# A change to a kernel

A Trainium2 kernel in raw Bass. Each change is traced through the code before it is run; then its result is given, and at the end why.

## The inputs

From the reference program:

~~~python
D_MODEL = 1024
BATCH = 1
SEQ = 512
DEPTH = 2
HEAD_DIM = 64
FOX_HEADS = 8
NSA_HEADS = 8
NSA_KV_HEADS = 2
NSA_GROUP = NSA_HEADS // NSA_KV_HEADS
CMP_BLOCK = 32
CMP_STRIDE = 16
CMP_HIDDEN = 4 * HEAD_DIM
SEL_BLOCK = 64
SEL_TOPK = 16
WINDOW = 512
Q_BLOCK = 128
ROPE_THETA = 500000.0
ROPE_DIM = HEAD_DIM // 4
D_FF = 4 * D_MODEL
RMS_EPS = 1e-6
FORGET_BIAS_INIT = 3.0
FORCE_SCORE = 1e6
NEG_BIG = -1e30
FOX_W = FOX_HEADS * HEAD_DIM
NSA_W = NSA_HEADS * HEAD_DIM
KV_W = NSA_KV_HEADS * HEAD_DIM
SPLITS = (FOX_W, FOX_W, FOX_W, FOX_HEADS, NSA_W, 6 * KV_W, 3 * NSA_HEADS, D_MODEL, D_MODEL)
D_IN = sum(SPLITS)
GRID_W = 64
ROPE_THETA_2 = 10000.0
EPS = 1e-6
PLE_DIM = 256
MLA_HEADS = 8
MLA_Q_LORA = 256
MLA_KV_LORA = 128
MLA_NOPE = 64
MLA_ROPE = 32
MLA_V = 64
GLA_HEADS = 4
GLA_DK = 64
GLA_DV = 128
GLA_GATE_RANK = 16
GLA_GATE_NORM = 16.0
GLA_CHUNK = 64
GQA_HEADS = 16
GQA_KV_HEADS = 4
GQA_HEAD_DIM = 64
N_EXPERTS = 16
EC_CAPACITY_FACTOR = 2
EXPERT_FF = 1024
def setup_inputs(seed=0):
    out = dict(first_inputs(seed))
    for name, value in second_inputs(seed + 1).items():
        if name != "x":
            out[name + "_2"] = value
    return out
def setup_inputs(seed=0):
    import zlib
    import numpy as np
    out = dict(_drawn_inputs(seed))
    spreads = {}
    factors = {'norm_mix': 5.205,
     'b_forget': 3.276,
     'cmp_pos': 8.0,
     'cmp_b1': 8.0,
     'cmp_b2': 6.051,
     'norm_mlp': 3.282,
     'mla_q_norm_2': 8.0,
     'mla_kv_norm_2': 8.0,
     'gla_gate_b_fwd_2': 8.0,
     'gla_gate_w_bwd_2': 3.178,
     'gla_gate_b_bwd_2': 8.0,
     'gla_norm_2': 8.0,
     'gqa_q_norm_2': 8.0,
     'gqa_k_norm_2': 8.0,
     'ple_gate_b_2': 8.0}
    for name, (base, spread) in spreads.items():
        noise = np.random.default_rng([zlib.crc32(name.encode()), seed]).standard_normal(out[name].shape)
        drawn = base * np.exp(spread * noise) if base else spread * noise
        out[name] = __import__('jax').numpy.asarray(drawn.astype(out[name].dtype))
    for name, factor in factors.items():
        out[name] = (out[name] * factor).astype(out[name].dtype)
    return out
~~~

## The kernel

This version passes the check below. Parts that the changes do not touch are left out, as marked.

~~~python
from contextlib import ExitStack, contextmanager
import itertools
import numpy as np
import concourse.bass as bass
from concourse import mybir
F32 = mybir.dt.float32
F32R = mybir.dt.float32r
U32 = mybir.dt.uint32
ALU = mybir.AluOpType
ACT = mybir.ActivationFunctionType
AX = mybir.AxisListType
P = 128
T = 512
TT = T // P
D = 1024
DC = D // P
BANK = 512
NB = 8
RING = 4
SLOT = 2048
SPLITS = 2
EPS = 1e-6
NEG = -1e30
HD = 64
DEPTH = 2
LEAD = -1
H1 = 8
LO = 32
COL_QA, COL_KA, COL_VA, COL_F, COL_QB = 0, 512, 1024, 1536, 1544
# ... lines 30 to 34 left out
CMP_HID = 256
ALPHA = (2.0 * DEPTH) ** 0.25
NE = 16
# ... lines 38 to 43 left out
def sbuf(nc, name, shape, dt):
    return nc.sbuf_tensor(f"{name}_{next(SERIAL)}", shape, dt)
# ... lines 46 to 48 left out
    def __init__(self, eng, sem, base=0):
        self.eng, self.sem, self.n = eng, sem, base
# ... lines 51 to 70 left out
def stage(nc, label, names, clear=()):
    bank = SEMS.banks[SEMS.now]
    SEMS["now"] ^= 1
    sems = dict(zip(names.split(), bank, strict=False))
    assert len(sems) == len(names.split())
    with nc.Block() as block:
        @block.sync
        def _(sp):
            for run in runs_of(SEMS.used):
                sp.sem_clear(run)
        yield block, Names(**sems)
    SEMS["used"] = list(sems.values()) + list(clear)
# ... lines 83 to 101 left out
    def prefetch(self, eng, tiles, n=RING):
# ... lines 103 to 107 left out
def out(rows, cols, mm, a=None, v=None, behind=0, run=None, bank=None, first=True, final=True, needs=None):
# ... lines 109 to 111 left out
def flips(C, src, dst, n=DC, halves=False):
    return Names(C=C, src=src, dst=dst, n=n, rms=None, halves=halves)
# ... lines 114 to 117 left out
    return Names(C=C, src=lambda i, j: rows[:, i, j * P:(j + 1) * P], dst=h, n=DC,
                 halves=False, rms=Names(gain=gain))
def beside(names, sp, pe, act, dve, pool, sp_after=()):
    return Names(names=names, sp=sp, pe=pe, act=act, dve=dve, pool=pool, sp_after=dict(sp_after))
IDLE_PASSES = 12
def gemm(nc, label, ps, ring, tiles, pre=0, nxt=(), lead=None, also=(), side=None, banks=NB, kept=None, begun=False, carry=None):
# ... lines 124 to 133 left out
        marks = pair(nc, ctx, f"{label}_m", [P, n_w - len(whole)]) if len(whole) < n_w else None
# ... lines 135 to 143 left out
        last = [sum(len(os) for os in outs_of[:n + 1]) for n in range(len(tiles))]
        landed, per_slot = [], [0] * RING
# ... lines 146 to 150 left out
        first = tiles[0].kc if n_w and not tiles[0].raw else 1
        assert not (begun and lead)
        parts = 0 if begun else min(4, first)
# ... lines 154 to 160 left out
        bank = [k % banks if o.bank is None else o.bank for k, o in enumerate(outs)]
        before = [max((j for j in range(k) if bank[j] == bank[k] and (outs[j].a or outs[j].v)), default=None) for k in range(len(outs))]
# ... lines 163 to 338 left out
    return out(rows, T, [m for j, k in enumerate(ks) for m in products(w[:, j, c0:c0 + rows], acts[:, k, :])], **evac)
def tm(w, acts, i, c0, cols, ks, **evac):
    return out(P, cols, [m for j, k in enumerate(ks) for m in products(acts[:, k, i * P:(i + 1) * P], w[:, j, c0:c0 + cols])], **evac)
def to(dst, eng, scale=1.0, func=ACT.Copy):
# ... lines 343 to 345 left out
def split_into(nc, label, jobs):
    with stage(nc, label, "hi_done done") as (block, s):
        @block.scalar
        def _(act):
            for src, dst, scale in jobs:
                act.activation(dst.hi, src, ACT.Copy, scale=1.0 if scale is None else scale).then_inc(s.hi_done, 1)
# ... lines 352 to 381 left out
                    dve.tensor_copy(dst, ps[:, n % NB, :]).then_inc(s.evac_v, 1)
# ... lines 383 to 389 stand in the diff
        return {"causal": (i + 1) * P, "full": T}[kind]
    def first_q(kb):
        return kb * P if kind == "causal" else 0
# ... lines 393 to 400 stand in the diff
    def bank_of(g):
        return O_BANK + (chunks_done[g] - closes(g)) % 2
    pieces = [1 if c and (g == 0 or closes(g - 1)) else 0 for g, c in enumerate(gr.cmp for gr in groups)]
    mixed_by = [sum(TT + p for p in pieces[:g + 1]) for g in range(len(groups))]
    BEGIN_PARTS = 4
    def begin_part(step):
        q = [(n + 1) * nu // (BEGIN_PARTS + 1) for n in range(BEGIN_PARTS)].index(step)
        return slice(q * SLOT // BEGIN_PARTS, (q + 1) * SLOT // BEGIN_PARTS), q + 1
    begin_at = [(n + 1) * nu // (BEGIN_PARTS + 1) for n in range(BEGIN_PARTS)] if begin else []
    last_group = len(groups) - 1 if begin else len(groups)
    begin_ready = ring.sets[ring.now][0]
    with ExitStack() as ctx:
        def sb(name, shape):
            return ctx.enter_context(sbuf(nc, f"{label}_{name}", shape, F32))
# ... lines 415 to 420 left out
        top, total, inv = (sb(n, [P, 8, 2]) for n in ("top", "total", "inv"))
# ... lines 422 to 428 left out
        with stage(nc, label, names) as (block, s):
            def landing(g, i):
# ... lines 431 to 441 stand in the diff
            @block.tensor
            def _(pe):
                def scores(u):
                    g, i = units[u]
                    n = keys(i)
                    if u >= 2:
                        pe.wait_ge(s.exped, 2 * (u - 1))
                    banks = [ps[:, S_BANK + 2 * (u % 2) + a, :] for a in range(2)]
                    more = []
# ... lines 451 to 461 stand in the diff
                    if cmp and u == 0:
                        pe.wait_ge(s.sel_made, 1)
                    for j, (a, lhsT, rhs, lo, hi) in enumerate(more):
                        mm = pe.matmul(banks[a][:, lo:hi], lhsT, rhs, start=False, stop=(j >= len(more) - 2))
                    mm.then_inc(s.scored, 1)
                def flip(u):
# ... lines 468 to 473 left out
                    for a in range(2):
                        for kb in range(n // P):
                            mm = pe.transpose(flat[:, a * n + kb * P:a * n + (kb + 1) * P], probs[:, u % (LAG + 1), a, kb * P:(kb + 1) * P], C.ident[:, :])
                    mm.then_inc(s.flipped, 1)
# ... lines 478 to 484 stand in the diff
                            pe.wait_ge(s.o_done, chunks_done[g] - closes(g) - 1)
                        if pieces[g]:
                            r = groups[g].cmp
                            for a in range(2):
# ... lines 489 to 494 stand in the diff
                    mm.then_inc(s.mixed, 1)
# ... lines 496 to 527 left out
            def _(act):
                def exponentials(u):
                    g, i = units[u]
                    n = keys(i)
                    act.wait_ge(s.maxed, u + 1)
                    if u > LAG:
                        act.wait_ge(s.flipped, u - LAG)
                    if u >= 8:
                        act.wait_ge(s.inverse, u - 7)
# ... lines 537 to 543 stand in the diff
                        return
                    act.wait_ge(s.flipped, u + 1)
                    if g >= sets:
                        act.wait_ge(s.mixed, mixed_by[g - 1] - (TT - 1 - i) if kind == "causal" else mixed_by[g - 2])
                    act.activation(*landing(g, i), ACT.Copy).then_inc(s.copied_a, 1)
                def keep(g):
                    if closes(g) and g < last_group:
                        act.wait_ge(s.mixed, mixed_by[g])
                        act.activation(oT.hi[:, groups[g].chunk, :], ps[:, bank_of(g), :], ACT.Copy).then_inc(s.o_hi, 1)
                for step in range(nu + LAG + 2 + TT):
# ... lines 554 to 561 left out
                    if step in begin_at:
                        cols, q = begin_part(step)
                        act.wait_ge(begin_ready, 16)
                        act.activation(begin.hi[:, cols], ring.slots[:, 0, cols], ACT.Copy).then_inc(s.begun_hi, 1)
# ... lines 566 to 571 left out
            def _(pool):
                for u in range(nu):
                    if cmp and u == C_SCORES + 2:
# ... lines 575 to 577 left out
                        pool.tensor_tensor(v, v, c_small[:, 1, :].unsqueeze(2).broadcast_to(shape), ALU.mult).then_inc(s.c_normed, 1)
                    g, i = units[u]
                    n = keys(i)
                    pool.wait_ge(s.inverse, u + 1)
                    for a in range(2):
                        p = probs[:, u % (LAG + 1), a, 0:n]
                        gate = groups[g].gate(a, i) if groups[g].gate else C.ones[:, 0:1]
# ... lines 585 to 587 left out
            def _(dve):
                def peaks(u):
# ... lines 590 to 595 stand in the diff
                        dve.wait_ge(s.peaked, u + 1)
                        peak = dve.tensor_tensor(top[:, u % 8, :], top[:, u % 8, :], groups[g].sharp(i), ALU.mult)
                    peak.then_inc(s.maxed, 1)
                def inverses(u):
                    g, i = units[u]
                    dve.wait_ge(s.exped, 2 * (u + 1))
                    if u >= 8:
                        dve.wait_ge(s.normed, u - 7)
                    dve.reciprocal(inv[:, u % 8, :], total[:, u % 8, :]).then_inc(s.inverse, 1)
                def take(u):
                    g, i = units[u]
                    if by_act[u]:
                        return
# ... lines 609 to 615 stand in the diff
                        dve.wait_ge(s.o_hi, chunks_done[g])
                        dve.tensor_tensor(oT.lo[:, c, :], ps[:, bank_of(g), :], oT.hi[:, c, :].bitcast(F32), ALU.subtract).then_inc(s.o_done, 1)
                v = pc[:, :, :, :, :].rearrange("p a i r n -> p (a i r) n") if cmp else None
                for step in range(nu + LAG + 2 + TT):
                    if cmp and step == 0:
                        dve.tensor_copy(cmp.sel[:, :, :], C.heads.unsqueeze(2).broadcast_to([P, H1, P])).then_inc(s.sel_made, 1)
                    u = step - LAG - 2 - (TT - 1)
                    if u >= 0 and u % TT == TT - 1:
                        keep(u // TT)
                    if step < nu:
# ... lines 626 to 633 stand in the diff
                        dve.wait_ge(s.c_scored, 1)
                        c_ps = ps[:, 6:8, :].rearrange("p a (j n) -> p (a j) n", n=32)
                        dve.tensor_reduce(c_small[:, 0, :], c_ps, AX.X, ALU.max).then_inc(s.c_max, 1)
                        dve.wait_ge(s.c_max, 1)
                        dve.tensor_tensor(v, c_ps, c_small[:, 0, :].unsqueeze(2).broadcast_to([P, 32, 32]), ALU.subtract).then_inc(s.c_less, 1)
# ... lines 639 to 660 left out
    act_chain.link(act.activation(t, t, ACT.Exp, scale=-1.0))
# ... lines 662 to 664 left out
def block1_layer(nc, ps, ring, C, x, I, l, pre, nxt):
    with ExitStack() as ctx:
        def sb(name, shape, c=ctx):
            return c.enter_context(sbuf(nc, name, shape, F32))
# ... lines 669 to 671 left out
        y_tiles, mixed_of, oT_of = mix_tiles(I, l, sga, sgb)
        y_begun = pair(nc, ctx, "y_begun", [P, SLOT])
        with ExitStack() as c2:
            kvc, qa = sb("kvc", [P, 4, T], c2), sb("qa", [P, 4, T], c2)
            kc2, vc2 = kvc[:, 0:2, :], kvc[:, 2:4, :]
            negc = c2.enter_context(sbuf(nc, "negc", [P, T], F32R))
            ka, va = (sb(n, [P, 4, T], c2) for n in ("ka", "va"))
# ... lines 679 to 684 stand in the diff
                            lambda w: [fm(w, h, 128 * j, P, range(DC), **to(dst[:, j0 + j, :], "AV"[j], scale)) for j in range(2)])
            def by_token(cols, outs):
                return tile(DC, 256, lambda slot: [(slot[:, :, a:a + w], W(w_in, DC, b, w)) for a, b, w in cols],
                            lambda w: [tm(w, h, i, 0, 256, range(DC), **to(outs[:, i, :], "AV"[i % 2])) for i in range(TT)])
            def heads(cols, evacs):
# ... lines 690 to 703 left out
            small, small_loads = compress_tables(nc, c2, I, l, (sga[0:1, 6, CMP_HID:2 * CMP_HID], sga[0:1, 7, P:P + CMP_HID]))
            tail = sb("n1_tables", [P, BANK], c2)
            side = prepare_beside(ps, C, I, fg, g, kvc, negc, (qb, ksd, kwd), sga, sgb, tail, small, small_loads)
            tiles = [columns(COL_QB + 256 * n, qb, s8, 2 * n) for n in range(2)]
# ... lines 708 to 715 left out
            tiles += [gates(dst, COL_GA + 1024 * m + 256 * n, 2 * n) for m, dst in enumerate((sga, sgb)) for n in range(4)]
            kcmp, vcmp = side.kcmp, side.vcmp
# ... lines 718 to 724 stand in the diff
                    return slice(64 * a, 64 * a + 64)
                groups = []
# ... lines 727 to 730 left out
                for c in range(4):
                    for b, kk in ((1, ksd), (2, kwd)):
                        groups.append(Names(chunk=4 + c, qk=lambda a, c=c, kk=kk: (qb[rows(a), c, :], kk[rows(a), c // 2, :]),
                                            v=lambda a, kb, c=c, b=b: vsw[:, kb, (b - 1) * 128 + c // 2 * 64:(b - 1) * 128 + c // 2 * 64 + 64],
                                            bias=None, gate=lambda a, i, c=c, b=b: g[:, i, 6 * c + 3 * a + b:6 * c + 3 * a + b + 1],
# ... lines 736 to 742 stand in the diff
            oT_of.append(h)
            w_out = residual_tiles(I["w_out"][l], mixed, DC, added(x), needs=lambda q: 8 * q + 7)
# ... lines 745 to 747 left out
QUARTERS, HOMES, IN_TURN = 4, 3, 11
# ... lines 749 to 755 left out
def feed_forward(nc, ctx, ps, ring, C, x, w_up, w_down, gain, nxt):
    def sb(name, shape):
        return ctx.enter_context(sbuf(nc, name, shape, F32))
# ... lines 759 to 763 left out
    ones, small = sb("mlp_ones", [P, P]), sb("mlp_small", [P, 4, TT])
# ... lines 765 to 785 left out
        at = number(m, n) % HOMES
# ... lines 787 to 792 left out
        at = slice(i * P, i * P + P)
# ... lines 794 to 1160 left out
def mix_tiles(I, l, sga, sgb):
# ... lines 1162 to 1173 left out
    tiles = [tile(4, 512, lambda slot, name=name, c=c: [(slot, W(I[name][l], 4, 512 * c, 512))],
# ... lines 1175 to 1178 left out
def residual_tiles(w, actT, chunks, add, row0=0, needs=None, pairwise=False):
    held, quarters = [], chunks // 4
    def piece(w, c, i, q, **more):
        return out(P, 512, [m for j in range(4) for m in products(actT[:, 4 * q + j, i * P:(i + 1) * P], w[:, j, :])],
                   bank=4 * c + i, first=(q == 0), needs=needs(q) if needs and c == 0 and i == 0 else None, **more)
# ... lines 1184 to 1201 left out
def nothing(eng, s):
    pass
# ... lines 1204 to 1214 stand in the diff
                sp.dma_start(x[:, 0, :], I["x"][0][0:P, :]).then_inc(x_in[0], 16)
                with nc.allow_non_contiguous_dma("small tables"):
# ... lines 1217 to 1222 left out
                sp.wait_ge(s.tables_in, 16 * len(tables))
            @block.scalar
            def _(act):
                act.wait_ge(s.columns_in, 16)
                act.activation(st[:, 2, 0:1], C.eps[:, :], ACT.Sqrt)
                for i in range(TT):
                    act.wait_ge(x_in[i], 16)
                    act.activation(rows[:, i, :], x[:, i, :], ACT.Square, accum_out=st[:, 0, i:i + 1]).then_inc(s.squared, 1)
# ... lines 1231 to 1237 stand in the diff
                for i in range(TT):
                    dve.wait_ge(s.std, i + 1)
                    dve.reciprocal(C.rstd[:, i:i + 1], st[:, 1, i:i + 1]).then_inc(s.rstd, 1)
                    dve.wait_ge(s.rstd, i + 1)
                    dve.tensor_scalar(rows[:, i, :], x[:, i, :], C.rstd[:, i:i + 1], None, ALU.mult).then_inc(s.scaled, 1)
def final_norm_beside(C, x, grow, gain_dram, at):
    def sp(sp, s):
        sp.dma_start(grow[:, :], gain_dram.rearrange("(a n) -> a n", a=1).broadcast_to([P, D])).then_inc(s.n_gain, 16)
    def scale(i):
# ... lines 1247 to 1251 left out
def layer_norm_beside(nc, ctx, C, x, gain_dram, bias_dram, label):
# ... lines 1253 to 1256 left out
    def sp(sp, s):
        for n, dram in enumerate((gain_dram, bias_dram)):
            sp.dma_start(rows[:, n, :], dram.rearrange("(a n) -> a n", a=1).broadcast_to([P, D])).then_inc(s.l_rows, 16)
# ... lines 1260 to 1277 left out
    def row(i, both=True):
# ... lines 1279 to 1282 left out
    def deviation(i):
        def go(act, s):
            act.wait_ge(s.l_moments, i + 1)
            act.activation(st[:, i, 2:3], st[:, i, 1:2], ACT.Sqrt, bias=C.eps[:, :]).then_inc(s.l_std, 1)
# ... lines 1287 to 1290 left out
    def sb(name, shape):
        return ctx.enter_context(sbuf(nc, name, shape, F32))
    cols = sb("ccols", [P, 32])
# ... lines 1294 to 1304 left out
PREP_BANKS = 6
# ... lines 1306 to 1340 left out
        for dst, src in ((cos, I["c_cos1"]), (sin, I["c_sin1"])):
            sp.dma_start(dst, src).then_inc(s.r_tables, 16)
    def load_small(sp, s):
        for dst, src in loads:
# ... lines 1345 to 1449 left out
        first = g[:, 0, 0:24].rearrange("p (h b) -> p h b", b=3)[:, :, 0]
# ... lines 1451 to 1473 left out
    side = beside(names, sp, {8: flip_gates, OUT_CMP: blocks_ready, OUT_GA + 1: flip_hidden, OUT_GA + 2: second_layer, OUT_GA + 4: swap_compressed},
                  {11: forget, 13: open_gates, OUT_CMP_END: gelu_ready, OUT_GA: rotations_done, OUT_GA + 3: keep_keys, OUT_GB + 4: forget_done},
                  {6: rotate(0), 7: rotate(1), 9: make_blocks, 11: rotate(2), 13: rotate(3), 15: sum_logs, OUT_GA + 1: keep_hidden, OUT_GA + 3: keep_values, OUT_GA + 7: rotate_keys},
                  pool, {3: load_small, 6: swap_pair(0), 7: swap_pair(1), 8: swap_pair(2), 9: swap_pair(3)})
    side.update(kcmp=kcmp, vcmp=vcmp, h_tm=h_tm, blk=blk, b1=b1)
    return side
def sums_norm(nc, label, ps, C, jobs, add, back, ring=None, nxt=()):
# ... lines 1481 to 1522 left out
def even_beside(nc, ctx, ps, C, I, x, ring, n_split, cq, ckv, cs, gq, gk, lr, og, small, gains, add, back):
    def sb(name, shape, dt=F32):
        return ctx.enter_context(sbuf(nc, name, shape, dt))
# ... lines 1526 to 1531 left out
    tables = [(gains[:, 0:2], I["mla_q_norm_2"][0].rearrange("(j p) -> p j", p=P)),
              (gains[:, 2:3], I["mla_kv_norm_2"][0].rearrange("(j p) -> p j", p=P)), (add[:, :, :], I["c_add2"]), (back[:, :, :], I["c_back2"])]
# ... lines 1534 to 1537 left out
    landed = 16 * len(tables)
    roots, rs = cum[0:2, 0:2, :], cs[0:2, 0, :]
    back_r = cs.hi[0:2, 1, 0:3 * P].rearrange("p (n m) -> p n m", n=3)
    squares = [first_ex[:, 0, :], first_ex[:, 1, :], spare[:, 3, :]]
# ... lines 1542 to 1551 left out
        for dst, src in tables:
# ... lines 1553 to 1649 left out
    def exponentials(*ns):
        def go(act, s):
            if ns[0] == 0:
                decays(act, s)
            for n in ns:
# ... lines 1655 to 1662 left out
                act.activation(ex[n % 2][:, 1, :], cum[:, at(c, d), :], ACT.Exp, scale=-1.0).then_inc(s.e_exped, 1)
# ... lines 1664 to 1685 left out
    def keep_a(n):
        def go(act, s):
            act.wait_ge(s.e_flipped, n + 1)
            act.activation(cum[:, at(*jobs[n]), :], ps[:, FLIP_BANK + n, :], ACT.Copy).then_inc(s.e_kept, 1)
# ... lines 1690 to 1706 left out
    side = beside(names, sp,
# ... lines 1708 to 1712 left out
                   22: keep_v(1), 24: keep_v(3)},
# ... lines 1714 to 1747 stand in the diff
                    i, d = groups[g]
                    if g:
                        pe.wait_ge(s.masked, g)
# ... lines 1751 to 1754 left out
                    mm.then_inc(s.scored, 1)
                def mix(g):
                    i, d = groups[g]
                    pe.wait_ge(s.masked, g + 1)
# ... lines 1759 to 1761 left out
                    mm.then_inc(s.mixed, 1)
                def states(i):
                    parts = [(n, c, d) for n in (2 * i, 2 * i + 1) for c in range(2) for d in range(2) if (d, n) not in ((0, 0), (1, nch - 1))]
# ... lines 1765 to 1768 left out
                    mm.then_inc(s.out_done, 1)
                for m, (step, d) in enumerate(updates):
                    n, _ = order[d][step]
                    b = (n % 2) * GC
                    if m >= 2:
                        pe.wait_ge(s.updated, m - 1)
# ... lines 1775 to 1777 left out
                    mm.then_inc(s.grown, 1)
                    if m in behind:
# ... lines 1780 to 1785 stand in the diff
                    states(i)
# ... lines 1787 to 1804 stand in the diff
                    dve.copy_predicated(att[:, d, :, :], mask[:, d, :, :].bitcast(U32),
                                        ps[:, S_BANK_G:S_BANK_G + 2, 0:256]).then_inc(s.masked, 1)
                for m, (step, d) in enumerate(updates):
                    n, to = order[d][step]
                    dve.wait_ge(s.grown, m + 1)
                    if step:
                        dve.wait_ge(s.updated, m - 1)
                    for c in range(2):
                        for a in range(2):
                            rows, cols = slice(64 * a, 64 * a + 64), slice(128 * a, 128 * a + 128)
                            last = dve.scalar_tensor_tensor(st[rows, d, c, to, cols], st[rows, d, c, n, cols],
                                                            dec[rows, c, d, n:n + 1], ps[rows, m % 2, 256 * c + 128 * a:256 * c + 128 * a + 128], ALU.mult, ALU.add)
# ... lines 1817 to 1835 stand in the diff
            tile(DC, 192, lambda slot: [(slot[:, :, 0:160], W(w_in, DC, E["ckv"], 160)), (slot[:, :, 160:192], W(w_in, DC, E["lr"], 32))], None)]
# ... lines 1837 to 1862 left out
        qh, _, _, turned = late
# ... lines 1864 to 1866 left out
        _, kh, vm, _ = late
# ... lines 1868 to 1909 left out
def even_mixer(nc, outer, ps, ring, C, I, x, mixT, og, nxt):
    w_in, w_uq, w_ukv = I["w_in_even_2"][0], I["w_uq_2"][0], I["w_ukv_2"][0]
    E = EVEN
    with ExitStack() as ctx:
        def sb(name, shape, c=ctx):
            return c.enter_context(sbuf(nc, name, shape, F32))
        perm, cos, sin = sb("perm2", [P, P], outer), sb("cos2", [P, T], outer), sb("sin2", [P, T], outer)
        kx, cs = sb("kx", [96, T], outer), pair(nc, outer, "c_split", [P, 3, T])
        tables = [(perm[:, :], I["c_perm2"]), (cos[:, :], I["c_cos2"]), (sin[:, :], I["c_sin2"])]
        with ExitStack() as c2:
            small, back = sb("e_small", [P, P], c2), sb("back2", [2, 3, P], c2)
            gains, add, gain = small[:, 0:3], small[:, 8:14].rearrange("p (n m) -> p n m", m=2), small[:, 16:16 + DC]
            cq, ckv = sb("cq", [P, 2, T], c2), sb("ckv", [P, 1, T], c2)
# ... lines 1923 to 1928 stand in the diff
                    return tile(DC, 256, lambda slot: [(slot, W(w_in, DC, c0, 256))],
# ... lines 1930 to 1933 left out
                tiles = [
# ... lines 1935 to 1940 left out
                tiles += [tokens(E[n] + 256 * m, dst[:, :, 256 * m:256 * m + 256]) for n, dst in (("gv", gv), ("gr", gr)) for m in range(2)]
                with nc.allow_non_contiguous_dma("narrow columns"):
                    gemm(nc, "ei", ps, ring, tiles, 2, lead=rms_flips(C, C.gains[2 * DEPTH], h, ring), also=tables,
# ... lines 1944 to 1950 stand in the diff
            turned = sb("turned", [P, 2, T], c2)
            w_cs += [qh, kh, vm, turned]
            gemm(nc, "uq", ps, ring, uq, RING, side=ropes_beside(nc, c2, ps, qh, kh, kx, turned, perm, cos, sin), banks=TURN_BANK)
        groups = [Names(chunk=c, qk=lambda a, c=c: (qh[:, 2 * c + a, :], kh[:, 2 * c + a, :]),
# ... lines 1955 to 1959 left out
def odd_mixer(nc, ps, ring, C, I, x, mixT, nxt, begin):
    w_in = I["w_in_odd_2"][0]
    with ExitStack() as ctx:
        def sb(name, shape, c=ctx):
            return c.enter_context(sbuf(nc, name, shape, F32))
        q, k, v, rq = sb("oq", [P, 8, T]), sb("ok", [P, 4, T]), sb("ov", [P, TT, 256]), sb("orq", [P, TT, 16])
        with ExitStack() as c2:
# ... lines 1967 to 1976 left out
            tiles = [tile(DC, 256, lambda slot: [(slot, W(w_in, DC, 1024, 256))],
# ... lines 1978 to 1987 left out
        groups = [Names(chunk=c, qk=lambda a, c=c: (q[rows(a), c, :], k[rows(a), c // 2, :]),
                        v=lambda a, kb, c=c: v[:, kb, HD * (c // 2):HD * (c // 2) + HD], bias=None, gate=None, cmp=None,
                        sharp=lambda i, c=c: rq[:, i, 2 * c:2 * c + 2]) for c in range(8)]
# ... lines 1991 to 1993 left out
    def sb(name, shape, dt=F32):
        return ctx.enter_context(sbuf(nc, name, shape, dt))
    Q_OUT, V_OUT = 2, 10
    turning = [(q[:, 0:2, :], 0), (q[:, 2:4, :], 1), (k[:, 0:2, :], None), (q[:, 4:6, :], 2), (k[:, 2:4, :], None), (q[:, 6:8, :], 3)]
    before = [sum(x.shape[1] for x, _ in turning[:n]) for n in range(len(turning) + 1)]
    small, back = sb("o_small", [P, BANK]), sb("back3", [8, 4, P])
# ... lines 2000 to 2004 left out
    gn = [I[n][0].rearrange("(d a) -> d a", a=1) for n in ("gqa_q_norm_2", "gqa_k_norm_2")]
    tables = ([(gains[64 * m:64 * m + 64, n:n + 1], gn[n]) for m in range(2) for n in range(2)]
              + [(ones[:, :], I["c_add3"]), (back[:, :, :], I["c_back3"]), (cos[:, :], I["c_cos3"]), (sin[:, :], I["c_sin3"])])
# ... lines 2008 to 2023 left out
        for dst, src in tables:
# ... lines 2025 to 2135 left out
    side = beside(names, sp,
                  {3: sum_keys(0), 4: sum_keys(2), 5: flip_keys, 6: then(spread_keys(0), sum_queries(0)), 7: spread_keys(2), 8: sum_queries(1),
                   9: sum_queries(2), V_OUT + 1: sum_queries(3)},
                  {2: square_keys, 4: root_keys, 5: split_hi, 7: root_queries(0), 9: root_queries(1), V_OUT: root_queries(2), V_OUT + 2: root_queries(3)},
                  {2: tables_in, 4: invert_keys, 5: then(split_lo, rotate(0)), 6: scale_keys(0), 7: then(scale_keys(2), rotate(1)),
                   8: then(invert_queries(0), rotate(2)), 9: then(invert_queries(1), rotate(3)), V_OUT: then(invert_queries(2), rotate(4)),
# ... lines 2142 to 2147 left out
    def sb(name, shape):
        return ctx.enter_context(sbuf(nc, f"{name}{i}", shape, F32))
# ... lines 2150 to 2321 left out
        def sb(name, shape, dt=F32):
            return ctx.enter_context(sbuf(nc, f"{name}{i}", shape, dt))
# ... lines 2324 to 2626 left out
def block2_layer(nc, ps, ring, C, x, I, i, store, nxt):
    late, w_p = {n: [] for n in ("xT", "pb", "acc")}, []
    ple = ple_tiles(I, i, late["xT"], late["pb"], C, late["acc"], w_p)
    with ExitStack() as ctx:
# ... lines 2631 to 2636 left out
        else:
# ... lines 2638 to 2640 left out
            lead = flips(C, lambda i, j: og[:, i, j * P:(j + 1) * P], mixT[:, 4:8, :], 4)
        gemm(nc, f"w_o{i}", ps, ring, w_o, RING, ple, lead, side=layer_norm_beside(nc, ctx, C, x, I["ln1_g_2"][i], I["ln1_b_2"][i], f"ln1{i}"),
             kept=begun, begun=begun is not None, carry=carry)
    with ExitStack() as ctx:
        def sb(name, shape, c=ctx):
            return c.enter_context(sbuf(nc, f"{name}{i}", shape, F32))
# ... lines 2647 to 2651 left out
        E = Names(front=front, xe=xe, sel_now=sel_now, pos_now=pos_now, aff_now=aff_now,
                  ready=[ctx.enter_context(nc.semaphore(f"ex{i}_ready{n}")) for n in range(AHEAD)], order=[I[n][i] for n in ("w1_2", "w3_2", "w2_2")])
# ... lines 2654 to 2663 left out
def build(nc, I, result, sizes=None):
    with ExitStack() as ctx:
        def sb(name, shape):
            return ctx.enter_context(sbuf(nc, name, shape, F32))
        SEMS.update(banks=[[ctx.enter_context(nc.semaphore(f"stage{a}_{n}")) for n in range(MOST_NAMES)] for a in range(2)], now=0, used=[])
# ... lines 2669 to 2672 left out
        gains = sb("gains", [P, (2 * DEPTH + 1) * DC])
# ... lines 2674 to 2680 stand in the diff
        for i in range(DEPTH):
# ... lines 2682 to 2690 left out
def swap(n, starts, half):
    m = np.zeros((n, n), np.float32)
    for a in starts:
        for j in range(half):
            m[a + half + j, a + j] = -1.0
            m[a + j, a + half + j] = 1.0
    return m
# ... lines 2698 to 2706 stand in the diff
    c["c_columns"] = np.stack([q >= CMP_BLOCK - 1, np.full(P, EPS)], 1)
    inv = np.float32(500000.0) ** (-np.arange(8, dtype=np.float32) / np.float32(8))
# ... lines 2709 to 2713 left out
    for n, rot, rows, starts, size in ((2, 32, list(range(16)) * 8, (0, 32, 64, 96), P), (3, 64, list(range(32)) * 4, (0, 64), P)):
        ax = rot // 2
        base = np.float32(10000.0) ** (-np.arange(0, ax, 2, dtype=np.float32) / np.float32(ax))
        row, col = np.arange(T) // 64, np.arange(T) % 64
# ... lines 2718 to 2750 left out
~~~

## The check

Each version is built for the chip and then run in the instruction-level simulator with its race detector on. The run must end, and the outputs must be finite and agree with the reference within bounds. A version can fail by a data race, a semaphore race, a deadlock, NaN or inf, wrong values, a read of memory that it has not written, or a refusal by the build. The simulator fills memory that was never written with NaN and refuses most reads of bytes that still belong to an earlier tile.

## Change 1, to the kernel above

~~~diff
--- before.py
+++ after.py
@@ -383,7 +383,7 @@
 S_BANK, T_BANK, O_BANK = 0, 4, 6
 LAG = 3
 C_SCORES, C_FLIP = 2, LAG + TT - 1
-def attention(nc, label, ps, C, groups, kind, oT, ring, nxt, cmp=None, scratch=None, begin=None):
+def attention(nc, label, ps, C, groups, kind, oT, ring, nxt, cmp=None, scratch=None, mask=None, begin=None):
     units = [(g, i) for g in range(len(groups)) for i in range(TT)]
     nu = len(units)
     def keys(i):
@@ -393,8 +393,10 @@
     by_act = [i in (1, 2) for _, i in units]
     def on_act(u):
         return sum(by_act[:u + 1])
+    def parts_of(u):
+        return 2 if kind == "causal" and units[u][1] == TT - 1 else 1
     def on_dve(u):
-        return u + 1 - sum(by_act[:u + 1])
+        return sum(parts_of(v) for v in range(u + 1) if not by_act[v])
     def closes(g):
         return g == len(groups) - 1 or groups[g + 1].chunk != groups[g].chunk
     chunks_done = [sum(closes(j) for j in range(g + 1)) for g in range(len(groups))]
@@ -431,11 +433,11 @@
                 n = keys(i)
                 src = ps[:, T_BANK:T_BANK + 2, :].rearrange("p b n -> p (b n)")[:, 0:2 * n]
                 return probsT[:, g % sets, :, 0:n // P, i * P:(i + 1) * P], src.rearrange("p (a k q) -> p a k q", a=2, q=P)
-            def landed(eng, u):
+            def landed(eng, u, parts=None):
                 if on_act(u):
                     eng.wait_ge(s.copied_a, on_act(u))
                 if on_dve(u):
-                    eng.wait_ge(s.copied_v, on_dve(u))
+                    eng.wait_ge(s.copied_v, on_dve(u) - (parts_of(u) - parts if parts else 0))
             @block.sync
             def _(sp):
                 ring.prefetch(sp, nxt, 2 if cmp else RING)
@@ -451,11 +453,6 @@
                     for a in range(2):
                         if groups[g].bias:
                             more.append((a, *groups[g].bias(a, n), 0, n))
-                    if kind == "causal":
-                        for half in range(2):
-                            for a in range(2):
-                                later = C.later[HD * a:HD * a + HD, :]
-                                more.append((a, later[:, P * half:P * half + P], later[:, 2 * P:], n - P + HD * half, n - P + HD * half + HD))
                     for a in range(2):
                         q, k = groups[g].qk(a)
                         mm = pe.matmul(banks[a][:, 0:n], q[:, i * P:(i + 1) * P], k[:, 0:n], start=True, stop=not more)
@@ -478,7 +475,7 @@
                 def mix(g, kb):
                     opens = g == 0 or closes(g - 1)
                     if kb == 0:
-                        landed(pe, TT * g + TT - 1)
+                        landed(pe, TT * g + TT - 1, 1)
                         if cmp and g == 0:
                             pe.wait_ge(s.c_copied, 2)
                         if opens and chunks_done[g] - closes(g) > 1:
@@ -489,6 +486,8 @@
                                 mm = pe.matmul(ps[64 * a:64 * a + 64, bank_of(g), :], cmp.v[r, :], pcT[r, a, :], start=True, stop=False)
                             mm.then_inc(s.mixed, 1)
                     q0 = first_q(kb)
+                    if parts_of(TT * g + TT - 1) > 1 and kb == TT // 2:
+                        landed(pe, TT * g + TT - 1)
                     for a in range(2):
                         mm = pe.matmul(ps[64 * a:64 * a + 64, bank_of(g), q0:T], groups[g].v(a, kb), probsT[:, g % sets, a, kb, q0:T],
                                        start=(opens and kb == 0 and not pieces[g]), stop=(closes(g) and kb == TT - 1))
@@ -537,7 +536,7 @@
                     for a in range(2):
                         act.activation(probs[:, u % (LAG + 1), a, 0:n], ps[:, S_BANK + 2 * (u % 2) + a, 0:n], ACT.Exp,
                                        bias=top[:, u % 8, a:a + 1], accum_out=total[:, u % 8, a:a + 1],
-                                       scale=groups[g].sharp(i)[:, a:a + 1] if groups[g].sharp else 1.0).then_inc(s.exped, 1)
+                                       scale=groups[g].sharp(i)[:, a:a + 1] if groups[g].sharp else 1.0 if mask is None else -1.0).then_inc(s.exped, 1)
                 def take(u):
                     g, i = units[u]
                     if not by_act[u]:
@@ -590,6 +589,13 @@
                     g, i = units[u]
                     dve.wait_ge(s.scored, u + 1)
                     b = S_BANK + 2 * (u % 2)
+                    if mask is not None:
+                        n = keys(i)
+                        for a in range(2):
+                            peak = dve.tensor_tensor_reduce(ps[:, b + a, 0:n], ps[:, b + a, 0:n], mask[:, T - n:T], -1.0, -3.0 * NEG,
+                                                            ALU.add, ALU.min, top[:, u % 8, a:a + 1])
+                        peak.then_inc(s.maxed, 1)
+                        return
                     peak = dve.tensor_reduce(top[:, u % 8, :], ps[:, b:b + 2, 0:keys(i)], AX.X, ALU.max, negate=True)
                     if groups[g].sharp:
                         peak.then_inc(s.peaked, 1)
@@ -609,7 +615,10 @@
                     dve.wait_ge(s.flipped, u + 1)
                     if g >= sets:
                         dve.wait_ge(s.mixed, mixed_by[g - 1] - (TT - 1 - i) if kind == "causal" else mixed_by[g - 2])
-                    dve.tensor_copy(*landing(g, i)).then_inc(s.copied_v, 1)
+                    dst, src = landing(g, i)
+                    step = keys(i) // P // parts_of(u)
+                    for k in range(0, keys(i) // P, step):
+                        dve.tensor_copy(dst[:, :, k:k + step, :], src[:, :, k:k + step, :]).then_inc(s.copied_v, 1)
                 def keep(g):
                     if closes(g) and g < last_group:
                         c = groups[g].chunk
@@ -626,8 +635,8 @@
                         peaks(step)
                     if 1 <= step <= nu:
                         inverses(step - 1)
-                    if step in begin_at:
-                        cols, q = begin_part(step)
+                    if step - 2 in begin_at:
+                        cols, q = begin_part(step - 2)
                         dve.wait_ge(s.begun_hi, q)
                         dve.tensor_tensor(begin.lo[:, cols], ring.slots[:, 0, cols], begin.hi[:, cols].bitcast(F32), ALU.subtract).then_inc(s.begun_lo, 1)
                     if cmp and step == C_SCORES:
@@ -679,6 +688,7 @@
             fg, qb = sb("fg", [32, T], c2), sb("qb", [P, 4, T], c2)
             ksd, kwd = (sb(n, [P, 2, T], c2) for n in ("ksd", "kwd"))
             vsw, g = sb("vsw", [P, TT, 256], c2), sb("g", [P, TT, 32], c2)
+            later = sb("later", [P, T], c2)
             s8 = HD ** -0.5
             def columns(c0, dst, scale=1.0, j0=0):
                 return tile(DC, 256, lambda slot: [(slot, W(w_in, DC, c0, 256))],
@@ -718,7 +728,7 @@
             with ExitStack() as c3:
                 lead = rms_flips(C, C.gains[2 * l], h, ring)
                 with nc.allow_non_contiguous_dma("narrow columns"):
-                    gemm(nc, "in", ps, ring, tiles, pre, lead=lead, side=side, banks=PREP_BANKS, kept=y_begun)
+                    gemm(nc, "in", ps, ring, tiles, pre, lead=lead, also=[(later[:, :], I["c_later"])], side=side, banks=PREP_BANKS, kept=y_begun)
             with ExitStack() as c3:
                 sel = c3.enter_context(sbuf(nc, "sel", [P, H1, P], F32R))
                 def rows(a):
@@ -736,7 +746,7 @@
                                             cmp=slice(32 * c, 32 * c + 32) if b == 1 else None, sharp=None))
                 cmp = Names(sel=sel, qk=lambda c, a: (qb[rows(a), c, :], kcmp[rows(a), c // 2, :]), v=vcmp,
                             gate=g[:, :, 0:24:3].rearrange("q i (r a) -> q a i r", a=2))
-                carry = attention(nc, "at", ps, C, groups, "causal", h, ring, y_tiles, cmp, kvc, begin=y_begun)
+                carry = attention(nc, "at", ps, C, groups, "causal", h, ring, y_tiles, cmp, kvc, later, begin=y_begun)
         with ExitStack() as c2:
             mixed = pair(nc, c2, "mixed", [P, DC, T])
             mixed_of.append(mixed)
@@ -1204,11 +1214,10 @@
 def opening(nc, C, x, ring, I, columns, gains, nxt):
     rows, st = norm_rows_of(ring), C.norm_st
     with ExitStack() as ctx:
-        later = ctx.enter_context(sbuf(nc, "later_f32", [P, 2 * P + HD], F32))
         cmp = ctx.enter_context(sbuf(nc, "cmp_f32", [P, TT, 32], F32))
         with stage(nc, "n0", "x_in0 x_in1 x_in2 x_in3 columns_in tables_in squared std rstd scaled copied") as (block, s):
             x_in = [s.x_in0, s.x_in1, s.x_in2, s.x_in3]
-            tables = [(C.ident[:, :], I["c_ident"]), (later[:, :], I["c_later"]), (cmp[:, :, :], I["c_cmp_neg"]), (C.heads, I["c_heads"]),
+            tables = [(C.ident[:, :], I["c_ident"]), (cmp[:, :, :], I["c_cmp_neg"]), (C.heads, I["c_heads"]),
                       (gains[:, :], I["gains"]), (C.ones[:, :], I["c_ones"][:, 0:HD])]
             @block.sync
             def _(sp):
@@ -1231,7 +1240,7 @@
                     act.wait_ge(s.squared, i + 1)
                     act.activation(st[:, 1, i:i + 1], st[:, 0, i:i + 1], ACT.Sqrt, scale=1.0 / D, bias=C.eps[:, :]).then_inc(s.std, 1)
                 act.wait_ge(s.tables_in, 16 * len(tables))
-                for dst, src in ((C.ident_r[:, :], C.ident[:, :]), (C.later[:, :], later[:, :]), (C.marks[:, :], C.heads), (C.cmp_neg[:, :, :], cmp[:, :, :])):
+                for dst, src in ((C.ident_r[:, :], C.ident[:, :]), (C.marks[:, :], C.heads), (C.cmp_neg[:, :, :], cmp[:, :, :])):
                     act.activation(dst, src, ACT.Copy).then_inc(s.copied, 1)
             @block.vector
             def _(dve):
@@ -1714,34 +1723,31 @@
                   pool, {3: load_tables})
     side.update(qg=qg, kg=kg, kut=cum[:, :, :].rearrange("p (c d) t -> p c d t", c=2), dec=dec)
     return side
-def gla(nc, ps, ring, C, I, G, v, r, og, nxt):
+def gla(nc, ps, ring, C, G, v, r, og, nxt, att, mask, gn):
     nch = T // GC
     with ExitStack() as ctx:
         def sb(name, shape, dt=F32):
             return ctx.enter_context(sbuf(nc, name, shape, dt))
         qg, kg, kut, dec = G.qg, G.kg, G.kut, G.dec
         st = ring.slots[:, :, :].rearrange("p (a b) (n e) -> p a b n e", a=2, n=nch)
-        att = sb("att", [P, 2, 2, 2 * P])
-        mask = sb("gmask", [P, 2, 2, 2 * P])
-        gn, sg, sm = sb("gnorm", [P, P]), sb("gsq", [P, TT, 512]), sb("gsm", [P, 3, TT, 4])
+        sg, sm = sb("gsq", [P, TT, 512]), sb("gsm", [P, 3, TT, 4])
         S_BANK_G, O_BANK_G = 2, 4
+        KEPT_BUSY = 6
         groups = [(i, d) for i in range(TT) for d in range(2)]
         order = [[(n, n + 1) for n in range(nch - 1)], [(n, n - 1) for n in range(nch - 1, 0, -1)]]
         updates = [(step, d) for step in range(nch - 1) for d in range(2)]
         behind = (1, 2, 4, 6, 7, 9, 11, 12)
-        with stage(nc, "gs", "small_in zeroed grown updated scored masked mixed out_done squares reduced std inverse scaled silu") as (block, s):
+        with stage(nc, "gs", "grown updated scored masked mixed out_done squares reduced std inverse silu gates_scaled") as (block, s):
             @block.sync
             def _(sp):
-                with nc.allow_non_contiguous_dma("small tables"):
-                    for d in range(2):
-                        for h in range(4):
-                            sp.dma_start(mask[:, d, h % 2, h // 2 * P:(h // 2 + 1) * P], I["c_gmask"][d]).then_inc(s.small_in, 16)
-                    sp.dma_start(gn[:, :], I["gla_norm_2"][0].rearrange("(a n) -> a n", a=1).broadcast_to([P, P])).then_inc(s.small_in, 16)
                 sp.wait_ge(s.out_done, TT)
                 ring.prefetch(sp, nxt)
             @block.gpsimd
             def _(pool):
-                pool.memset(att[:, :, :, :], 0.0).then_inc(s.zeroed, 1)
+                pool.wait_ge(s.silu, 1)
+                for i in range(TT):
+                    gate = r[:, i, :].rearrange("p (h e) -> p h e", h=4)
+                    pool.tensor_tensor(gate, gate, gn[:, :].unsqueeze(1).broadcast_to([P, 4, P]), ALU.mult).then_inc(s.gates_scaled, 1)
             @block.tensor
             def _(pe):
                 def scores(g):
@@ -1780,6 +1786,9 @@
                         scores(behind.index(m))
                         if behind.index(m):
                             mix(behind.index(m) - 1)
+                    if m < KEPT_BUSY:
+                        for _ in range(TT):
+                            pe.transpose(ps[:, S_BANK_G, 2 * P:3 * P], C.ident[:, :], C.ident[:, :])
                 mix(len(groups) - 1)
                 pe.wait_ge(s.updated, len(updates))
                 for i in range(TT):
@@ -1787,18 +1796,20 @@
             @block.scalar
             def _(act):
                 act.activation(r[:, :, :], r[:, :, :], ACT.Silu).then_inc(s.silu, 1)
-                for i in range(TT):
+                act.activation(C.norm_st[:, 2, 0:1], C.eps[:, :], ACT.Sqrt)
+                def squares(i):
                     act.wait_ge(s.out_done, i + 1)
                     act.activation(sg[:, i, :], ps[:, O_BANK_G + i, :], ACT.Square).then_inc(s.squares, 1)
+                squares(0)
+                for i in range(TT):
+                    if i + 1 < TT:
+                        squares(i + 1)
                     act.wait_ge(s.reduced, i + 1)
                     act.activation(sm[:, 1, i, :], sm[:, 0, i, :], ACT.Sqrt, scale=1.0 / 128, bias=C.eps[:, :]).then_inc(s.std, 1)
             @block.vector
             def _(dve):
                 def keep(g):
                     i, d = groups[g]
-                    if g == 0:
-                        dve.wait_ge(s.zeroed, 1)
-                        dve.wait_ge(s.small_in, 16 * 9)
                     dve.wait_ge(s.scored, g + 1)
                     if g >= 2:
                         dve.wait_ge(s.mixed, g - 1)
@@ -1817,19 +1828,20 @@
                     last.then_inc(s.updated, 1)
                     if m in behind:
                         keep(behind.index(m))
-                dve.wait_ge(s.silu, 1)
-                for i in range(TT):
+                def row_sums(i):
                     dve.wait_ge(s.squares, i + 1)
                     dve.tensor_reduce(sm[:, 0, i, :], sg[:, i, :].rearrange("p (h e) -> p h e", h=4), AX.X, ALU.add).then_inc(s.reduced, 1)
+                row_sums(0)
+                for i in range(TT):
+                    if i + 1 < TT:
+                        row_sums(i + 1)
                     dve.wait_ge(s.std, i + 1)
                     dve.reciprocal(sm[:, 2, i, :], sm[:, 1, i, :]).then_inc(s.inverse, 1)
                     dve.wait_ge(s.inverse, i + 1)
+                    dve.wait_ge(s.gates_scaled, i + 1)
                     for h in range(4):
-                        last = dve.scalar_tensor_tensor(sg[:, i, h * P:(h + 1) * P], ps[:, O_BANK_G + i, h * P:(h + 1) * P], sm[:, 2, i, h:h + 1],
-                                                        gn[:, :], ALU.mult, ALU.mult)
-                    last.then_inc(s.scaled, 1)
-                    dve.wait_ge(s.scaled, i + 1)
-                    dve.tensor_tensor(og[:, i, :], sg[:, i, :], r[:, i, :], ALU.mult)
+                        dve.scalar_tensor_tensor(og[:, i, h * P:(h + 1) * P], ps[:, O_BANK_G + i, h * P:(h + 1) * P], sm[:, 2, i, h:h + 1],
+                                                 r[:, i, h * P:(h + 1) * P], ALU.mult, ALU.mult)
 def even_tiles(I):
     w_in, E = I["w_in_even_2"][0], EVEN
     return [tile(DC, 256, lambda slot: [(slot, W(w_in, DC, E["cq"], 256))], None),
@@ -1923,6 +1935,14 @@
             gq, gk = sb("gq", [P, 2, T], c2), sb("gk", [P, 2, T], c2)
             gv, gr, lr = sb("gv", [P, TT, 512], c2), sb("gr", [P, TT, 512], c2), sb("lr", [2 * GRANK, T], c2)
             side = even_beside(nc, c2, ps, C, I, x, ring, lambda n: 4 + n, cq, ckv, cs, gq, gk, lr, og, small, gains, add, back)
+            att, mask, gn = sb("att", [P, 2, 2, 2 * P], c2), sb("gmask", [P, 2, 2, 2 * P], c2), sb("gnorm", [P, P], c2)
+            tables += [(mask[:, d, m % 2, m // 2 * P:(m // 2 + 1) * P], I["c_gmask"][d]) for d in range(2) for m in range(4)]
+            tables.append((gn[:, :], I["gla_norm_2"][0].rearrange("(a n) -> a n", a=1).broadcast_to([P, P])))
+            beside_projection = side.pool
+            def zero_first(pool, s):
+                pool.memset(att[:, :, :, :], 0.0)
+                beside_projection(pool, s)
+            side["pool"] = zero_first
             with ExitStack() as c3:
                 h = pair(nc, c3, "xT_e", [P, DC, T])
                 def tokens(c0, dst):
@@ -1944,7 +1964,7 @@
                          side=side, banks=4)
             w_cs = []
             uq = mla_tiles(w_uq, w_ukv, cs, w_cs)
-            gla(nc, ps, ring, C, I, side, gv, gr, og, uq)
+            gla(nc, ps, ring, C, side, gv, gr, og, uq, att, mask, gn)
         allot(nc, outer, mixT, "mixT0", [P, DC, T])
         qh, kh, vm = sb("qh", [96, 8, T]), sb("kh", [96, 8, T]), sb("vm", [P, TT, 512])
         with ExitStack() as c2:
@@ -2674,7 +2694,7 @@
         C = Names(gains=[gains[:, DC * n:DC * n + DC] for n in range(2 * DEPTH + 1)], ident=sb("ident", [P, P]), ones=sb("ones", [P, HD]), cmp_row=columns[:, 0:1], eps=columns[:, 1:2], rstd=columns[:, 4:8],
                   norm_st=columns[:, 8:24].rearrange("p (a t) -> p a t", a=4), heads=columns[:, 24:32],
                   **{n: ctx.enter_context(sbuf(nc, n, shape, F32R)) for n, shape in
-                     (("ident_r", [P, P]), ("later", [P, 2 * P + HD]), ("cmp_neg", [P, TT, 32]), ("marks", [P, H1]))})
+                     (("ident_r", [P, P]), ("cmp_neg", [P, TT, 32]), ("marks", [P, H1]))})
         opening(nc, C, x, ring, I, columns, gains, first_tiles(I["w_in"][0]))
         for l in range(DEPTH):
             block1_layer(nc, ps, ring, C, x, I, l, 2, first_tiles(I["w_in"][l + 1]) if l + 1 < DEPTH else even_tiles(I))
@@ -2698,9 +2718,7 @@
 def constants():
     q = np.arange(P)
     c = {"c_ident": np.eye(P), "c_ones": np.ones((P, P)), "c_heads": q[:, None] % LO == np.arange(H1)[None, :]}
-    r, row, last = q[:, None] % HD, q[None, :], q[:, None] % HD == HD - 1
-    first, second = (row == r) & ~last, np.where(last, row < HD, row == HD + r)
-    c["c_later"] = np.concatenate([first, second, np.where(last | (row[:, 0:HD] > r), NEG, 0.0)], 1)
+    c["c_later"] = np.where(np.arange(T)[None, :] - (T - P) > q[:, None], NEG, 0.0)
     end = np.arange(32) * CMP_STRIDE + CMP_BLOCK - 1
     tok = np.arange(T).reshape(TT, P).T
     c["c_cmp_neg"] = np.where(end[None, None, :] > tok[:, :, None], NEG, 0.0)
~~~

### Trace

1. Hunks in order.
- `attention` gains `mask`; `parts_of(u)` is 2 for causal units with i=3; `on_dve` sums parts (`copied_v`).
- `landed` takes `parts`; the mask matmuls on `C.later` are removed.
- `mix` waits for one part at kb=0, both at kb=2.
- Exp scale is -1 with a mask; `peaks` uses `tensor_tensor_reduce` in place on banks 0-3 into `top`; DVE `take` copies in parts.
- The `begin.lo` subtraction moves two steps later.
- `later` [P,T] is loaded through `also`; `C.later` and its table go; `c_later` is new.
- `gla`: `att`, `mask`, `gn` move to `even_mixer`; `zeroed`, `small_in`, `scaled` go, `gates_scaled` comes; filler transposes write bank 2, columns 256:384; extra Sqrt; `squares` and `row_sums` run one ahead; `og` is written directly.

2. Do the `copied_v` counts match? Causal, per group: i=0 gives 1, i=3 gives 2, i=1,2 go to ScalarE, so 3 per group. For i=0, `step` = 1//1 = 1, one copy. For i=3, `step` = 4//2 = 2, k=0,2, two increments. For g=0, u=3: `on_dve`=3; kb=0 waits 3-(2-1)=2, which covers unit 0 and key blocks 0,1 of unit 3; kb=2 waits 3. For g=1, u=7: 5, then 6. kb=1 reads block 1, inside the first part. For "full", `parts_of` is 1, `step`=4 and the wait subtracts 0, as before.

3. Does the split open banks 4 and 5 to a collision? For i=3, n=512, so a=0 lies in bank 4 and a=1 in bank 5, and each part reads both. `mix` writes banks 6,7 and reads `probsT` in SBUF. The wait at the head of `flip` is in lines 468-473, left out; a call `landed(pe, u)` without `parts` gives the full `on_dve`, which includes both parts.

4. Mask values. `c_later[q,j]` is NEG where j-384 > q. For i=0, `mask[:, 384:512]` is the triangle; for i=3 the whole row, with columns 0..383 zero. With scale -1 and `min`, PSUM receives -(s+mask) and `top` = min = -max(s+mask); the start value 3e30 exceeds the masked 1e30. Exp computes exp(-1·(-(s+mask)) + top) = exp(s+mask-max). Masked entries give exp(-1e30)=0. One input is PSUM, one SBUF, and the PSUM write is fp32, which the Trainium skill, "PSUM — Partial Sum Buffer", allows for VectorE. It does not describe this instruction's argument order; the reading above is the only one consistent with the Exp scale.

5. Ordering of the in-place write. DVE waits `scored >= u+1`; ScalarE waits `maxed >= u+1`; TensorE rewrites the banks after `exped >= 2*(u-1)`, which follows `maxed` of u-2. The increment sits on the a=1 instruction only; the a=0 instruction writes another bank and another column of `top`, on the same strict FIFO queue, the pattern of `last.then_inc(s.updated, 1)`. With `bias` None, `more` is now empty: `stop=not more` is True and `mm` is the a=1 scores matmul, so `scored` still counts once per unit. The `top` slot u%8 was read by Exp of u-8, and `scored` u+1 follows `exped` of u-2, which closes that reuse.

6. `later` is written by the DMA in stage "in" and read in stage "at". The completion wait for `also` is in the omitted body of `gemm`, as it is for `mask` and `gn`. It costs 2 KiB per partition; the total cannot be formed.

7. `begin`. `begin_at` peaks at 4·nu//5, so step+2 stays under nu+LAG+2+TT and all four parts still run. ScalarE raises `begun_hi` at the original step, so DVE only waits later. No cycle arises.

8. `opening`: the wait is `16 * len(tables)`, which follows the shorter list. `copied` now reaches 3, not 4; no printed line waits on it.

9. Waits removed in `gla`: `zeroed`, `small_in`, `silu` on DVE, `scaled`. The memset of `att` now runs on GpSimd in stage "ei", and its first use is in the next block, "gs". `silu` is covered by chain: Pool waits `silu`, DVE waits `gates_scaled >= i+1` before reading `r[:, i]`. `sg` is now written only by ScalarE. The extra Sqrt writes `norm_st[:, 2, 0:1]`, which nothing in the stage reads. The product (o·inv)·(silu·gn) is unchanged. Who reads `og` earlier as scratch belongs to the previous stage.

10. Lookahead. ScalarE: squares(0), squares(1), wait `reduced` 1, Sqrt 0, squares(2). DVE: row_sums(0), row_sums(1), wait `std` 1. `reduced` 1 needs `squares` 1 only, so no cycle; at i=3 both lookaheads stop. DVE reads bank 4+i after `squares >= i+1` has passed, while ScalarE reads bank 4+i+1 or later. The two engines never share an output bank.

11. Filler transposes: can they meet a DVE read of bank 2? `keep(g)` reads `ps[:, 2:4, 0:256]` on all 128 partitions after `dve.wait_ge(s.scored, g + 1)`. TensorE's stream:
- m=0: update, `grown` 1; four fillers into `ps[:, 2, 256:384]`. No reader yet.
- m=1: update; `scores(0)`, `scored` 1; no `mix` since the index is 0; four fillers follow with no wait.
- m=2: wait `updated` 1; update; `scores(1)` waits `masked` 1; `mix(0)` waits `masked` 1; four fillers.
- m=3: wait `updated` 2; update; four fillers.
- m=4: wait `updated` 3; update; `scores(2)` waits `masked` 2; `mix(1)`; fillers.
- m=5: wait `updated` 4; update; the last fillers.

12. On DVE the order is update 0, update 1, `keep(0)`, update 2, `keep(1)`, update 3, update 4, `keep(2)`, update 5. `keep(0)` needs only `scored` 1, raised before the m=1 fillers. TensorE first learns of `masked` 1 in `scores(1)`, after those fillers. So the m=1 fillers and `keep(0)` are unordered both ways. Likewise `keep(1)` needs `scored` 2; the m=2 fillers follow waits on `masked` 1 only, and the m=3 fillers follow `updated` 2, raised before even `keep(0)`. `keep(2)` against the m=4 fillers and the m=5 fillers (`updated` 4, raised before `keep(2)`) is the same. The omitted lines of `scores` and `mix` are unchanged and sit before the fillers.

13. Do disjoint columns save it? The bytes differ: 256:384 against 0:256. The same skill page states that a TensorE write and a VectorE read in one bank × quadrant collide even at disjoint columns, and that guarding goes by bank. Both accesses cover all four quadrants of bank 2. In the passing version no TensorE write entered bank 2 between `scored` g+1 and `masked` g+1; the fillers are the first. Their clearing of written-bits is harmless, since the scores are complete by then.

14. Weighing. Counts, values and lookaheads close. A refusal of `tensor_tensor_reduce` or of the SBUF total would come earlier, but no printed line shows one. The unordered pair in bank 2 follows from the printed waits on every schedule, first at m=1 against `keep(0)`. The forecast is a PSUM bank conflict in stage "gs", reported as a data race.

Verdict before the run: it fails with a data race (chance of passing: 14 in 100).

### Result

The version failed with a data race.

~~~text
PsumBankConflict: PSUM bank conflict (core 0): DVE READ(ps) and the earlier PE WRITE(ps) both use PSUM bank 2, partitions 0-31, and nothing orders them: the earlier instruction is PE instruction #7743 and engine DVE is only synchronized with PE instructions through #7739.
Prior Instruction I-14996 :  PE Matmult out=[dt.float32@ps_set+1280:[[4096, 128], [1, 128]]] in=[dt.float32@ident_4_set:[[128, 128], [1, 128]], dt.float32@ident_4_set:[[128, 128], [1, 128]]] start_tensor_calc=True stop_tensor_calc=True is_transpose=True tile_size=(128, 128) tile_position=(0, 0) 
Current Instruction I-15186 : DVE CopyPredicated wait:S[stage0_2]>=1 out=[dt.float32@att_140_set:[[1024, 128], [1, 512]]] in=[dt.uint32@gmask_141_set:[[1024, 128], [1, 512]], dt.float32@ps_set+1024:[[4096, 128], [512, 2], [1, 256]]]  update:S[stage0_3]++1
~~~

## Trying a fix

Steps 11 to 13 found it. PE instruction #7743 is a filler transpose into bank 2, columns 256:384 (`ps_set+1280`). The reader is the first `copy_predicated` of `keep`, waiting `scored` >= 1, which synchronizes DVE only through #7739. The fillers need a bank that no engine reads while they run.

~~~diff
--- before.py
+++ after.py
@@ -1789,5 +1789,5 @@
                     if m < KEPT_BUSY:
                         for _ in range(TT):
-                            pe.transpose(ps[:, S_BANK_G, 2 * P:3 * P], C.ident[:, :], C.ident[:, :])
+                            pe.transpose(ps[:, O_BANK_G + TT - 1, 2 * P:3 * P], C.ident[:, :], C.ident[:, :])
                 mix(len(groups) - 1)
                 pe.wait_ge(s.updated, len(updates))
~~~

Bank 7 first receives group 6 through `mix(6)`, at m=12, while the fillers end at m=5. Its first reader is `squares(3)`, after `out_done` 4. Updates use banks 0 and 1, scores 2 and 3, so no reader meets a filler. The risk is the left-out start flag of `mix`: it likely opens bank 7 afresh, since earlier stages leave data and written-bits there too. A second fault later in the program could still show. Chance of passing: 88 in 100.

The patched version passed the check.

The run confirms that fillers in bank 7 remove the conflict and that no second fault shows; the patched version was not run on a chip. It cures the fault: no bank that VectorE reads during the updates takes a filler, no wait is added, and no part of the change is given up. By the same reading bank 6 would serve too, since `mix(4)` comes at m=9; that was not run. The start flag of `mix` was named as left out; the run shows only that the results agree. The output banks of `mix` and of the updates are also on left-out lines: they are read from the banks that `squares` and the update's `scalar_tensor_tensor` take.

## Why change 1 failed

The deciding rule is in the Trainium skill, "PSUM — Partial Sum Buffer": two engines on one bank × quadrant collide even at disjoint columns. Before the change, `scores` waited for `masked` before TensorE wrote the bank again, and nothing followed `scored` into it. A chip is exposed too: if the accesses overlap in time, it reports status 1004 and the read can be wrong (not run).

The trace in hindsight. Steps 11 to 13 decided it, and they hold.

The version reached simulation, so step 14's doubts about a refusal of `tensor_tensor_reduce` or of SBUF space are settled. The patched version keeps the other hunks and passes, so their counts, mask signs and lookaheads hold together in the simulator, though no run tested a hunk alone. The later pairs with `keep(1)` and `keep(2)` were not reported, and leave with the repair.

Resting on left-out lines: step 3 (wait in `flip`), step 6 (`also` completion), step 8 (waits on `copied`), step 13 (banks of the passing version's matmuls). Step 4's argument order was inferred.

To carry over. When filler matmuls or transposes are added to keep TensorE busy, list every ScalarE or VectorE access to the target PSUM bank in the quadrants that the fillers write, and check that it is ordered with the fillers; unused columns of a bank are not free while another engine is accessing the same quadrants of it.
